# A change to a kernel

A Trainium2 kernel in raw Bass. Each change is traced through the code before it is run; then its result is given, and at the end why.

## The inputs

From the reference program:

~~~python
D_MODEL = 1024
BATCH = 1
SEQ = 256
DEPTH = 1
HEAD_DIM = 64
N_Q_HEADS = 8
N_KV_HEADS = 2
Q_PER_KV = N_Q_HEADS // N_KV_HEADS
ATTN_WIDTH = N_Q_HEADS * HEAD_DIM
KV_WIDTH = N_KV_HEADS * HEAD_DIM
WINDOW = 128
ATTN_BLOCK = WINDOW
ROPE_THETA = 10000.0
CONV_WIDTH = D_MODEL - ATTN_WIDTH
CONV_K = 3
IN_PROJ_WIDTH = ATTN_WIDTH + 2 * KV_WIDTH + 3 * CONV_WIDTH
SPLITS = (ATTN_WIDTH, ATTN_WIDTH + KV_WIDTH, ATTN_WIDTH + 2 * KV_WIDTH,
          ATTN_WIDTH + 2 * KV_WIDTH + CONV_WIDTH, ATTN_WIDTH + 2 * KV_WIDTH + 2 * CONV_WIDTH)
PEER_HEADS = 8
PEER_KEYS = 128
PEER_EXPERTS = PEER_KEYS * PEER_KEYS
PEER_TOPK = 16
PEER_QDIM = 256
PEER_HALF = PEER_QDIM // 2
PEER_CHUNK = 128
N_MOD = 6
EPS = 1e-6
NEG = -1e30
N_META = 16
S5_WIDTH = D_MODEL // 2
S5_GROUP = 16
S5_GROUPS = S5_WIDTH // S5_GROUP
S5_STATE = 64
DT_MIN = 1e-3
DT_MAX = 1e-1
M_HEADS = 4
M_DK = D_MODEL // 8
M_DV = D_MODEL // 4
M_QK_WIDTH = M_HEADS * M_DK
M_V_WIDTH = M_HEADS * M_DV
M_CHUNK = 64
def setup_inputs(seed=0):
    out = dict(first_inputs(seed))
    for name, value in second_inputs(seed + 1).items():
        if name != "x":
            out[name + "_2"] = value
    return out
def setup_inputs(seed=0):
    import zlib
    import numpy as np
    out = dict(_drawn_inputs(seed))
    spreads = {}
    factors = {'norm1_g': 6.857,
     'q_norm_g': 8.0,
     'k_norm_g': 8.0,
     'sinks': 64.0,
     'attn_out_g': 8.0,
     'conv_out_g': 8.0,
     'norm2_g': 8.0,
     'peer_wq': 3.906,
     'peer_subkeys': 3.933,
     'peer_u': 4.337,
     'peer_v': 3.873,
     'qk_conv_b_2': 8.0,
     's5_lambda_re_2': 64.0,
     's5_lambda_im_2': 58.248,
     's5_log_dt_2': 60.952,
     's5_b_re_2': 64.0,
     's5_b_im_2': 64.0,
     's5_c_re_2': 64.0,
     's5_c_im_2': 64.0,
     'm_norm_g_2': 7.803,
     'ln1_b_2': 2.681,
     'b_up_2': 4.607,
     'ln2_b_2': 2.759}
    for name, (base, spread) in spreads.items():
        noise = np.random.default_rng([zlib.crc32(name.encode()), seed]).standard_normal(out[name].shape)
        drawn = base * np.exp(spread * noise) if base else spread * noise
        out[name] = __import__('jax').numpy.asarray(drawn.astype(out[name].dtype))
    for name, factor in factors.items():
        out[name] = (out[name] * factor).astype(out[name].dtype)
    return out
~~~

## The kernel

This version passes the check below. Parts that the changes do not touch are left out, as marked.

~~~python
from contextlib import ExitStack
import math
import numpy as np
import concourse.bass as bass
from concourse import mybir
ALU = mybir.AluOpType
ACT = mybir.ActivationFunctionType
F32 = mybir.dt.float32
U32 = mybir.dt.uint32
I32 = mybir.dt.int32
X = mybir.AxisListType.X
P = 128
D = 1024
KD = D // P
SEQ = 256
TT = SEQ // P
META = 16
LEN = META + SEQ
HD = 64
NQ, NKV = 8, 2
QPK = NQ // NKV
AW = NQ * HD
QKW = (NQ + NKV) * HD
CW = D - AW
CT = CW // P
THETA = 10000.0
EPS = 1e-6
LN_EPS = 1e-5
NEG = -1e30
HEADS, KEYS, TOPK = 8, 128, 16
HP = 2 * HEADS
S5G, S5H, S5P = 32, 16, 64
SI = S5G * S5P // P
MH, DK, DV = 4, 128, 256
FF = 4 * D
ALPHA = 2.0 ** 0.25
LOWEST = -3.0e38
TWO_PI = 2.0 * math.pi
C1 = 6.28125
C2 = float(np.float32(np.round((TWO_PI - C1) * 2.0 ** 22) / 2.0 ** 22))
C3 = TWO_PI - C1 - C2
PI_IN = 3.1415925
RING = 3
CHUNK = 4096
GW = 12
STEPS = 8
NR = 6
ACC = 4
ROUTE = 2 * TOPK
EXPERTS = HEADS * TOPK
H2_BANK = (6, 0)
SUM_BANK = 2
WQ_AT = {4: 8, 6: 9, 8: 10, 10: 11, 20: 12, 24: 13, 28: 14, 32: 15}
SCORE_AT = {12: 2, 34: 3}
PACK = [("c", KD), ("conv_w", 3 * CT), ("conv_g", CT), ("b_uqk", 12), ("qk_w", 32), ("qk_b", 8),
        ("lam_re", SI), ("lam_im", SI), ("s5_d", 4), ("b_up", FF // P)]
PACK_AT, PACK_W = {}, 0
for _name, _w in PACK:
    PACK_AT[_name] = (PACK_W, PACK_W + _w)
    PACK_W += _w
U0, Q0, K0, V0, O0, IF0, GS0, GM0 = 0, 512, 1024, 1536, 2560, 3584, 3592, 4616
def plan():
    chunks, groups = [], []
    def add(name, w, c, n, k0=0, kt=KD, gs=()):
        chunks.append((name, w, k0, kt, c, n))
        groups.append(list(gs))
    def ada(lo, hi):
        for i in range(lo, hi):
            add("ada", "ada_w", 512 * i, 512, gs=[("ada", i)])
    ada(0, 4)
    add("in1", "w_in", 0, 512, gs=[("q1", t) for t in range(TT)])
    add("in1", "w_in", 512, 256, gs=[("kv1", t) for t in range(TT)])
    for j, nm in enumerate(("cb", "cc", "cu")):
        add("in1", "w_in", 768 + 512 * j, 512, gs=[(nm, m) for m in range(4)])
    ada(4, 12)
    for n in range(2):
        add("out1", "w_out", 512 * n, 512, gs=[("out1", TT * n + t) for t in range(TT)])
    for n in range(4):
        add("wq", "peer_wq", 512 * n, 512, gs=[("wq", 4 * n + m) for m in range(4)])
    by_tile = [(nm + str(t), m) for t in range(TT) for nm in ("u", "q2", "k2") for m in range(4)]
    for nm, c in (("u", U0), ("q2", Q0), ("k2", K0)):
        add("in2", "w_in_2", c, 512, gs=by_tile if nm == "k2" else [])
    for n in range(2):
        add("in2", "w_in_2", V0 + 512 * n, 512, gs=[("v2", 3 * n + t) for t in range(3)])
    for nm, c in (("o2", O0), ("gs", GS0), ("gm", GM0)):
        for n in range(2):
            add("in2", "w_in_2", c + 512 * n, 512, gs=[(nm, TT * n + t) for t in range(TT)])
    for n in range(2):
        add("glu", "s5_w_glu_2", D * n, D, kt=4, gs=[("glu", 4 * n + i) for i in range(4)])
    for n in range(2):
        add("mo", "m_w_out_2", 512 * n, 512, gs=[("mo", TT * n + t) for t in range(TT)])
# ... lines 92 to 98 left out
CHUNKS, GROUPS = plan()
LAST_USE = {i: gs[-1] for i, gs in enumerate(GROUPS) if gs}
LAST_WQ = max(i for i, c in enumerate(CHUNKS) if c[0] == "wq")
for _i, _nm in enumerate(("u1", "q21", "k21")):
    LAST_USE[LAST_WQ + 1 + _i] = (_nm, 3)
NARROW = {("wq", _i): (0, 1) for _i in range(8, HP)}
for _i in range(4):
    NARROW.update({("u0", _i): (6, 7), ("q20", _i): (6, 7), ("k20", _i): (0, 1)})
GROUP_BANK, GROUP_USE = {}, {}
# ... lines 108 to 117 left out
def build(nc, T, out):
    with ExitStack() as ctx:
        def sb(name, shape, dt=F32):
            return ctx.enter_context(nc.sbuf_tensor(name, shape, dt))
        def sem(name):
            return ctx.enter_context(nc.semaphore(name))
        def over(ap, axis, n):
            ap = ap.unsqueeze(axis)
            shape = list(ap.shape)
            shape[axis] = n
            return ap.broadcast_to(shape)
        ring = sb("weight_ring", [P, RING, CHUNK])
        xres = sb("xres", [P, TT, D])
        featT = sb("featT", [P, KD, LEN])
        hbuf = sb("hbuf", [P, TT, D])
        modr = sb("modr", [P, 6 * D])
        wk = sb("work", [P, 8704])
        G = sb("gathered", [P, GW * D])
# ... lines 136 to 141 left out
        iota_t = sb("iota_t", [P, LEN])
        iota16 = sb("iota16", [P, TOPK])
        zeros = sb("zeros", [P, P])
        rope_t = sb("rope_t", [P, 4, TT, HD // 2])
        inv_freq = sb("inv_freq", [P, HD // 2])
        uT = sb("uT", [P, 4, LEN])
        expert_idx = sb("expert_idx", [P, 2, ROUTE], U32)
        expert_gate = sb("expert_gate", [P, 2, ROUTE])
        bn = sb("bn", [P, TT, 2, 6])
        mv = sb("mean_var", [P, TT + 1, 2])
        dots = sb("dots", [P, TOPK])
        gel = sb("gel", [P, TOPK])
        wgt = sb("wgt", [P, TOPK])
        st = sb("stats", [P, 96])
        pos_i = sb("pos_i", [P, TT], I32)
# ... lines 157 to 162 left out
        psum = ctx.enter_context(nc.psum_tensor("psum", [P, 8, 512], F32))
        def pk(name):
            a, b = PACK_AT[name]
            return pack[:, a:b]
# ... lines 167 to 169 left out
        S = G[:, 3840:4864].rearrange("p (j k) -> p j k", j=QPK)
# ... lines 171 to 179 left out
        rp = wk[:, 2304:3584].rearrange("p (n a b) -> p n a b", n=2, b=HD // 2)
        A1, A2, attn_g = vec[:, 0:D], vec[:, D:2 * D], vec[:, 2 * D:2 * D + AW]
        qg, kg = vec[:, 2560:2624], vec[:, 2624:2688]
        sinks = vec[:, 2688:2696]
        shift1, scale1, gate1, shift2, scale2, gate2 = (modr[:, D * i:D * (i + 1)] for i in range(6))
        qpT = wk[:, 0:4096].rearrange("p (a t) -> p a t", a=HP)
        skT = wk[:, 4096:6144].rearrange("p (a k) -> p a k", a=HP)
        rt = wk[:, 6144:8704]
        cand = rt[:, 512:1024].rearrange("p (h n) -> p h n", h=2)
        onehot = rt[:, 1024:1536]
        vals = rt[:, 1536:1600].rearrange("p (a k) -> p a k", a=4)
        ids_u = rt[:, 1600:1664].bitcast(U32).rearrange("p (a k) -> p a k", a=4)
        ids_f = rt[:, 1664:1728].rearrange("p (h s k) -> p h s k", s=2, k=TOPK)
        top = rt[:, 1728:1760].rearrange("p (h k) -> p h k", h=2)
        pos_u = rt[:, 1760:1792].bitcast(U32).rearrange("p (h k) -> p h k", h=2)
        ab_u = rt[:, 1792:1856].bitcast(U32).rearrange("p (s n) -> p s n", s=2)
        ab_f = rt[:, 1856:1920].rearrange("p (s n) -> p s n", s=2)
        pick = rt[:, 1920:1984].rearrange("p (s n) -> p s n", s=2)
        rsm = rt[:, 1984:1988]
        sc = wk[:, 0:4096].rearrange("p (b t a k) -> p b t a k", b=4, t=TT, a=4)
        rows = G[:, :].rearrange("p (s n) -> p s n", s=NR)
        h2_rows = [psum[:, b:b + 2, :].rearrange("p b n -> p (b n)") for b in H2_BANK]
        diag = modr[:, 0:D].rearrange("p (s n) -> p s n", s=8)
        peer_out = modr[:, D:2 * D]
        ln0_g, ln0_b = vec[:, 0:D], vec[:, D:2 * D]
        xmeta = wk[0:META, 4096:5120]
        bc_raw = wk[:, 5120:6144].rearrange("p (s i h) -> p s i h", s=4, i=SI)
        bb = wk[:, 6144:7168].rearrange("p (s i h) -> p s i h", s=4, i=SI)
        bd = wk[:, 7168:8192].rearrange("p (s n) -> p s n", s=2)
        s5c = wk[:, 8192:8448].rearrange("p (s i) -> p s i", s=16)
        s5k = wk[:, 8448:8464].bitcast(I32)
        turn_b = [mask[:, :, :].rearrange("p b (i n) -> p (b i) n", n=16),
                  rope_t[:, :, :, :].rearrange("p a t (i n) -> p (a t i) n", n=16)]
        turn_ang_a = wk[:, 0:544].rearrange("p (s i n) -> p s i n", s=2, i=SI)
        turn_ang_b = wk[:, 544:1056].rearrange("p (s i n) -> p s i n", s=2, i=SI)
        turn_k = wk[:, 1056:1328].bitcast(I32).rearrange("p (i n) -> p i n", i=SI)
        turn_kf = wk[:, 1328:1600].rearrange("p (i n) -> p i n", i=SI)
        turn_raw = wk[:, 1600:1872].rearrange("p (i n) -> p i n", i=SI)
        turn_a = modr[:, 4248:4792].rearrange("p (s i n) -> p s i n", s=2, i=SI)
        bdT = modr[:, 0:1024].rearrange("p (s q n) -> p s q n", s=2, q=4)
        cd = modr[:, 1024:2048].rearrange("p (s i n) -> p s i n", s=2, i=SI)
# ... lines 221 to 223 left out
        vtok = G[:, 0:3072].rearrange("p (t n) -> p t n", t=3)
        otok = G[:, 3072:5120].rearrange("p (t n) -> p t n", t=TT)
        gs = G[:, 5120:7168].rearrange("p (t n) -> p t n", t=TT)
        gm = G[:, 7168:9216].rearrange("p (t n) -> p t n", t=TT)
        qkT = G[:, 9216:11392].rearrange("p (m n) -> p m n", m=8)
        row_b = G[0:MH, 11392:12208].rearrange("p (s n) -> p s n", s=3)
        QW = 4 * LEN
        s5t = [wk[:, QW * i:QW * (i + 1)].rearrange("p (i n) -> p i n", i=4) for i in range(8)]
        PT = wk[:, 0:3072].rearrange("p (b h n) -> p b h n", b=3, h=MH)
        hm = wk[:, 3072:5120].rearrange("p (t n) -> p t n", t=TT)
        tmp2 = wk[:, 5120:7168].rearrange("p (t n) -> p t n", t=TT)
        ffT = wk[:, 0:8192].rearrange("p (k n) -> p k n", k=FF // P)
        m_norm, ln1_g, ln1_b = vec[:, 0:D], vec[:, D:2 * D], vec[:, 2 * D:3 * D]
        ln2_g, ln2_b = modr[:, 0:D], modr[:, D:2 * D]
        fin = G[:, 0:2048].rearrange("p (t n) -> p t n", t=TT)
        ring_full = [sem(f"ring_full{i}") for i in range(RING)]
        bank_full = [sem(f"bank_full{i}") for i in range(8)]
        bank_free = [sem(f"bank_free{i}") for i in range(8)]
        turned = sem("turned")
        turn_read = sem("turn_read")
        row_full = [sem(f"row_full{i}") for i in range(NR)]
        slot_free = [sem(f"slot_free{i}") for i in range(NR)]
        S_ = {}
        def flag(name):
            if name not in S_:
                S_[name] = sem(name)
            return S_[name]
        def group_wait(eng, name, i):
            g = (name, i)
            eng.wait_ge(bank_full[GROUP_BANK[g]], GROUP_USE[g] + 1)
        def bank_of(name, i):
            return psum[:, GROUP_BANK[(name, i)], :]
        def read_out(ins, name, i):
            ins.then_inc(bank_free[GROUP_BANK[(name, i)]], 1)
        block = ctx.enter_context(nc.Block())
        ss, sd, rs = (st[:, 2 * i:2 * i + 2] for i in range(3))
        qss, qrs = st[:, 12:32], st[:, 32:52]
        rmax, esink, den4 = st[:, 52:56], st[:, 56:60], st[:, 60:64]
        c_act = st[:, 64:72]
        eps_c, ln_eps_c = st[:, 72:73], st[:, 73:74]
        gcol = col2[:, 0:20]
        enm, dens, rden = col2[:, 20:28], col2[:, 28:36], col2[:, 36:44]
# ... lines 266 to 277 left out
        turns += [("m", t, 0) for t in range(TT)]
        turns += [("h2", t, q) for t in range(TT) for q in range(2)]
        turns += [("sc", t, b) for b in range(STEPS // TT) for t in range(TT)]
        turns += [("meta", 0, q) for q in range(2)]
        turns += [("h0", t, q) for t in range(TT) for q in range(2)]
        turns += [("if", c, 0) for c in range(2)] + [("bd", c, 0) for c in range(2)]
        turns += [("ga", 0, 0), ("den", 0, 0)]
        for nm in ("hm", "mix", "hb"):
            turns += [(nm, t, q) for t in range(TT) for q in range(2)]
        turn_no = {u: n for n, u in enumerate(turns)}
        def turn_bank(*u):
            return psum[:, 4 + turn_no[u] % 2, :]
        def turn_wait(eng, *u):
            eng.wait_ge(turned, turn_no[u] + 1)
        def turn_read_wait(eng, *u):
            eng.wait_ge(turn_read, turn_no[u] + 1)
        def read_wait(eng, name, i):
            g = (name, i)
            eng.wait_ge(bank_free[GROUP_BANK[g]], GROUP_USE[g] + 1)
        def summed_wait(eng, t):
            e = EXPERTS * (t + 1) - 1
            eng.wait_ge(slot_free[e % NR], e // NR + 1)
        def tile_range(t):
            return (0 if t == 0 else META + P), META + (t + 1) * P
        def rowvec(name, lo, hi):
            return T[name][lo:hi].partition_broadcast(P)
        @block.sync
        def _(sp):
            for c, (_, w, k0, kt, col, n) in enumerate(CHUNKS):
                if c >= RING:
                    if c - RING in LAST_USE:
                        group_wait(sp, *LAST_USE[c - RING])
                    else:
                        sp.wait_ge(flag("down_used"), c - RING - (len(CHUNKS) - 8) + 1)
                dst = ring[:, c % RING, 0:kt * n].rearrange("p (k n) -> p k n", k=kt)
                src = T[w].rearrange("(k p) n -> p k n", p=P)[:, k0:k0 + kt, col:col + n]
                sp.dma_start(dst, src).then_inc(ring_full[c % RING], 16)
                if c == LAST_WQ + RING:
                    turn_read_wait(sp, "sc", TT - 1, 3)
                    for dst, name in ((ln0_g, "ln0_g_2"), (ln0_b, "ln0_b_2")):
                        sp.dma_start(dst, rowvec(name, 0, D)).then_inc(flag("in_ln0"), 16)
                    sp.dma_start(xmeta, T["meta_tokens_2"]).then_inc(flag("in_ln0"), 16)
# ... lines 320 to 333 left out
        def _(pool):
# ... lines 335 to 337 left out
            pool.memset(mask[:, :, :], 0.0)
            pool.memset(causal[:, :], 1.0)
            pool.iota(iota_t[:, :], [[1, LEN]], base=0, channel_multiplier=0,
                      allow_small_or_imprecise_dtypes=True)
            pool.iota(iota16[:, :], [[1, TOPK]], base=0, channel_multiplier=0,
                      allow_small_or_imprecise_dtypes=True)
            for j in range(HD // 2):
                pool.memset(inv_freq[:, j:j + 1], float(np.float32(THETA) ** np.float32(-2.0 * j / HD)))
            pool.drain()
            pool.affine_select(out=ident[:, :], in_=ident[:, :], compare_op=ALU.not_equal, fill=1.0,
                               base=0, pattern=[[-1, P]], channel_multiplier=1)
            pool.affine_select(out=mask[:, 0, :], in_=mask[:, 0, :], compare_op=ALU.is_gt, fill=NEG,
                               base=0, pattern=[[1, P]], channel_multiplier=-1)
            pool.affine_select(out=mask[:, 1, :], in_=mask[:, 1, :], compare_op=ALU.is_ge, fill=NEG,
                               base=0, pattern=[[-1, P]], channel_multiplier=1)
            pool.affine_select(out=causal[:, :], in_=causal[:, :], compare_op=ALU.is_ge, fill=0.0,
                               base=0, pattern=[[1, P]], channel_multiplier=-1)
            pool.memset(eps_c, EPS)
            pool.memset(ln_eps_c, LN_EPS)
            pool.drain().then_inc(flag("consts"), 1)
            for e in range(TT * EXPERTS):
                r, k, slot = e // ROUTE, e % ROUTE, e % NR
                if k == 0:
                    pool.wait_ge(flag("idx_ready"), r + 1)
                if e >= NR:
                    pool.wait_ge(slot_free[slot], e // NR)
                pool.indirect_dma_start(
                    rows[:, slot, :], None, T["peer_uv"],
                    bass.IndirectOffsetOnAxis(ap=expert_idx[:, r % 2, k:k + 1], axis=0),
                ).then_inc(row_full[slot], 16)
            for t in range(3):
                for n in range(2):
                    read_wait(pool, "v2", 3 * n + t)
            pool.wait_ge(flag("in_bias2"), 64)
            pool.tensor_tensor(vtok[0:META, 0, :], vtok[0:META, 0, :], vec[0:META, 0:D], ALU.add)
            pool.tensor_tensor(vtok[:, 1:3, :], vtok[:, 1:3, :], over(vec[:, 0:D], 1, TT),
                               ALU.add).then_inc(flag("v_ready"), 1)
            for i, (nm, dst) in enumerate((("o2", otok), ("gs", gs), ("gm", gm))):
                for j in range(2 * TT):
                    read_wait(pool, nm, j)
                pool.tensor_tensor(dst, dst, over(vec[:, D * (i + 1):D * (i + 2)], 1, TT),
                                   ALU.add).then_inc(flag("gate_biased"), 1)
            pool.drain()
            pool.dma_start(m_norm, rowvec("m_norm_g_2", 0, D)).then_inc(flag("in_ln1"), 16)
            pool.dma_start(ln1_g, rowvec("ln1_g_2", 0, D)).then_inc(flag("in_ln1"), 16)
            pool.dma_start(ln1_b, rowvec("ln1_b_2", 0, D)).then_inc(flag("in_ln1"), 16)
            pool.wait_ge(flag("glu_read"), 1)
            pool.dma_start(ln2_g, rowvec("ln2_g_2", 0, D)).then_inc(flag("in_ln2"), 16)
            pool.dma_start(ln2_b, rowvec("ln2_b_2", 0, D)).then_inc(flag("in_ln2"), 16)
        @block.tensor
        def _(pe):
            used = [0]
            def begin_turn(*u):
                if turn_no[u] >= 2:
                    pe.wait_ge(turn_read, turn_no[u] - 1)
                return turn_bank(*u)
            def transpose_tile(name, t, src, rows_=P, ready=None):
                for q in range(2):
                    bank = begin_turn(name, t, q)
                    if ready and q == 0:
                        pe.wait_ge(*ready)
                    for j in range(4):
                        k = 4 * q + j
                        last = pe.transpose(bank[:, j * rows_:(j + 1) * rows_],
                                            src[:, k * P:(k + 1) * P], ident[0:rows_, 0:rows_])
                    last.then_inc(turned, 1)
            def next_chunk():
                c = used[0]
                used[0] += 1
                pe.wait_ge(ring_full[c % RING], 16 * (c // RING + 1))
                kt, n = CHUNKS[c][3], CHUNKS[c][5]
                return ring[:, c % RING, 0:kt * n].rearrange("p (k n) -> p k n", k=kt)
            def group(name, i, lhs, rhs, kt, m, n):
                bank, use = GROUP_BANK[(name, i)], GROUP_USE[(name, i)]
                if use:
                    pe.wait_ge(bank_free[bank], use)
                for k in range(kt):
                    last = pe.matmul(psum[0:m, bank, 0:n], lhs(k), rhs(k),
                                     start=(k == 0), stop=(k == kt - 1))
                last.then_inc(bank_full[bank], 1)
            def by_token(name, i, t, w, src, n=512, col=0, kt=KD, base=0, m=P):
                group(name, i, lambda k: src[:, k, base + t * P:base + t * P + m],
                      lambda k: w[:, k, col:col + n], kt, m, n)
            def by_feature(name, i, w, m, lo, hi):
                group(name, i, lambda k: w[:, k, m * P:(m + 1) * P], lambda k: featT[:, k, lo:hi],
                      KD, P, hi - lo)
            def ada(i):
                w = next_chunk()
                group("ada", i, lambda k: crep[:, k, :], lambda k: w[:, k, :], KD, P, 512)
            pe.wait_ge(flag("crep_ready"), 1)
            pe.wait_ge(flag("consts"), 1)
            for i in range(4):
                ada(i)
            def tile_by_tile(name, src, ready, products, turn=None, before=None):
                w = {}
                units = 1 if turn else 2
                def tile(t):
                    if turn:
                        turn(t)
                    else:
                        transpose_tile(name, t, src[:, t, :], ready=(flag(ready), t + 1))
# ... lines 439 to 450 left out
            def two_chunks(nm):
                return [(nm, lambda t: t, 512), (nm, lambda t: TT + t, 512)]
# ... lines 453 to 525 left out
            def turn_attention(t):
                bank = begin_turn("m", t, 0)
                pe.wait_ge(flag("attn_normed"), t + 1)
                for j in range(4):
                    last = pe.transpose(bank[:, j * P:(j + 1) * P], attn[:, t, j * P:(j + 1) * P],
                                        ident[:, :])
                last.then_inc(turned, 1)
            tile_by_tile("m", None, None, two_chunks("out1"), turn=turn_attention,
                         before="conv_merged")
            def score_step(b):
                for a in range(4 * b, 4 * b + 4):
                    read_wait(pe, "wq", a)
                for t in range(TT):
                    bank = begin_turn("sc", t, b)
                    for j in range(4):
                        last = pe.matmul(bank[:, j * KEYS:(j + 1) * KEYS],
                                         qpT[:, 4 * b + j, t * P:(t + 1) * P], skT[:, 4 * b + j, :],
                                         start=True, stop=True)
                    last.then_inc(turned, 1)
            first_chunk("h2", "h2_ready", "wq")
            pe.wait_ge(flag("in_sk"), 16)
            score_step(0)
            w = next_chunk()
            for m in range(4):
                by_feature("wq", 4 + m, w, m, 0, SEQ)
            score_step(1)
            def sum_expert(e):
                slot = e % NR
                pe.wait_ge(flag("diag_full"), e + 1)
                for half in range(2):
                    mm = pe.matmul(psum[:, SUM_BANK + half, :], diag[:, e % 8, :],
                                   rows[:, slot, D + 512 * half:D + 512 * (half + 1)],
                                   start=(e % EXPERTS == 0), stop=(e % EXPERTS == EXPERTS - 1))
                    mm.then_inc((flag("diag_free"), slot_free[slot])[half], 1)
            in2_chunks = {}
            def tile_columns(nm, t):
                if t == 0:
                    in2_chunks[nm] = next_chunk()
                lo, hi = tile_range(t)
                for m in range(4):
                    by_feature(nm + str(t), m, in2_chunks[nm], m, lo, hi)
            for m in range(4, 8):
                read_wait(pe, "wq", m)
            wq_w = {}
            for e in range(EXPERTS):
                sum_expert(e)
                if e in WQ_AT:
                    a = WQ_AT[e]
                    if a % 4 == 0:
                        wq_w[a // 4] = next_chunk()
                    by_feature("wq", a, wq_w[a // 4], a % 4, 0, SEQ)
                if e in SCORE_AT:
                    score_step(SCORE_AT[e])
            pe.wait_ge(flag("sum_read"), 1)
            for e in range(EXPERTS):
                sum_expert(EXPERTS + e)
                if e == 40:
                    transpose_tile("meta", 0, xmeta, rows_=META, ready=(flag("meta_ready"), 1))
# ... lines 584 to 627 left out
            def s5_out(q):
                pe.wait_ge(flag("state_ready"), q + 1)
                for i in range(4):
                    for c in range(2):
                        last = pe.matmul(psum[32 * i:32 * i + 32, 6, 0:SEQ], cd[:, c, 4 * q + i, :],
                                         s5t[4 + c][:, i, META:LEN], start=(c == 0), stop=(c == 1))
                last.then_inc(flag("y_full"), 1)
# ... lines 635 to 664 left out
            def glu(z, n, w):
                for t in range(TT):
                    by_token("glu", 4 * z + 2 * n + t, t, w, gyT, col=512 * n, kt=4)
            pe.wait_ge(flag("gy_ready"), 4)
            w = next_chunk()
# ... lines 670 to 689 left out
            def key_tiles(t):
                return [(b, META if b == 0 else P) for b in range(t + 2)]
# ... lines 692 to 724 left out
            for n in range(8):
                w = next_chunk()
                pe.wait_ge(flag("ff_ready"), n + 1)
                for t in range(TT):
                    for half in range(2):
                        for k in range(4):
                            last = pe.matmul(psum[:, 4 + 2 * t + half, :],
                                             ffT[:, 4 * n + k, t * P:(t + 1) * P],
                                             w[:, k, 512 * half:512 * (half + 1)],
                                             start=(n == 0 and k == 0), stop=(n == 7 and k == 3))
                    if n == 7 and t == 0:
# ... lines 736 to 738 left out
        def _(act):
            def load(dst, src, name):
                act.dma_start(dst, src).then_inc(flag(name), 16)
# ... lines 742 to 751 left out
            def root(dst, src, n, eps, name):
                act.activation(dst, src, ACT.Sqrt, scale=1.0 / n, bias=eps).then_inc(flag(name), 1)
            def row_root(src, t, scratch, n, name):
                act.activation(scratch, src, ACT.Square, accum_out=ss[:, t:t + 1])
                act.drain()
                root(sd[:, t:t + 1], ss[:, t:t + 1], n, eps_c, name)
                act.drain()
# ... lines 759 to 763 left out
            act.activation(rope_t[:, 0:2, :, :], rope_t[:, 0:2, :, :], ACT.Sin).then_inc(
                flag("rope_tab"), 1)
            def read_turn(dst, src, *u, func=None, **kw):
                turn_wait(act, *u)
                ins = act.activation(dst, src, func, **kw) if func else act.copy(dst, src)
                ins.then_inc(turn_read, 1)
            def to_features(name, t, lo, width=P):
                for q in range(2):
                    src = turn_bank(name, t, q)[:, 0:4 * width].rearrange("p (j n) -> p j n", j=4)
                    read_turn(featT[:, 4 * q:4 * q + 4, lo:lo + width], src, name, t, q)
            def read_group(dst, name, i, n=512, m=P, func=None, **kw):
                group_wait(act, name, i)
                src = bank_of(name, i)[0:m, 0:n]
                ins = act.activation(dst, src, func, **kw) if func else act.copy(dst, src)
                read_out(ins, name, i)
# ... lines 779 to 803 left out
            def read_attention(t):
                src = turn_bank("m", t, 0).rearrange("p (j n) -> p j n", j=4)
                read_turn(featT[:, 0:4, t * P:(t + 1) * P], src, "m", t, 0)
# ... lines 807 to 826 left out
            def keep_rows(t):
                act.wait_ge(flag("h2_ready"), t + 1)
                act.copy(h2_rows[t], hbuf[:, t, :]).then_inc(flag("h2_kept"), 1)
            def read_scores(b):
                turn_wait(act, "sc", TT - 1, b)
                for t in range(TT):
                    src = turn_bank("sc", t, b).rearrange("p (a k) -> p a k", a=4)
                    read_turn(sc[:, b, t, :, :], src, "sc", t, b)
            def softmax_exp(r):
                act.wait_ge(flag("top_shifted"), r + 1)
                act.activation(top, top, ACT.Exp).then_inc(flag("top_exp"), 1)
# ... lines 838 to 840 left out
                if a == 3:
                    read_scores(0)
            softmax_exp(0)
            read_scores(1)
            def turn_tables():
                act.wait_ge(flag("turn_args"), 1)
                act.activation(turn_a, turn_ang_a, ACT.Sin)
                act.activation(turn_b[0], turn_ang_b[:, 0, :, :], ACT.Sin)
                act.activation(turn_b[1], turn_ang_b[:, 1, :, :], ACT.Sin).then_inc(flag("turn_tab"), 1)
            def weigh_expert(e):
                r, k, col = e // ROUTE, e % ROUTE, e % TOPK
                act.wait_ge(flag("dot_ready"), e + 1)
                act.activation(gel[:, col:col + 1], dots[:, col:col + 1], ACT.Gelu_apprx_tanh)
                act.drain()
                if k == 0:
                    act.wait_ge(flag("gate_ready"), r + 1)
                act.activation(wgt[:, col:col + 1], gel[:, col:col + 1], ACT.Copy,
                               scale=expert_gate[:, r % 2, k:k + 1])
                act.drain()
                if e >= 8:
                    act.wait_ge(flag("diag_free"), e - 7)
                act.activation(diag[:, e % 8, :], ident[:, :], ACT.Copy,
                               scale=wgt[:, col:col + 1]).then_inc(flag("diag_full"), 1)
            def ln_root(t, name, rows_=P, at=None):
                act.wait_ge(flag(name + "_var"), t + 1)
                at = t if at is None else at
                act.activation(sd[0:rows_, t:t + 1], mv[0:rows_, at, 1:2], ACT.Sqrt,
                               bias=ln_eps_c[0:rows_, :]).then_inc(flag(name + "_sd"), 1)
            def read_columns(nm, t, m):
                lo, hi = tile_range(t)
                if nm == "u":
                    dst = uT[:, m, lo:hi]
                else:
                    dst = qk_in[:, (0 if nm == "q2" else 4) + m, 3 + lo:3 + hi]
                at = 4 * ("u", "q2", "k2").index(nm) + m
                group_wait(act, nm + str(t), m)
                read_out(act.activation(dst, bank_of(nm + str(t), m)[:, 0:hi - lo], ACT.Identity,
                                        bias=pk("b_uqk")[:, at:at + 1]), nm + str(t), m)
            for e in range(EXPERTS):
                weigh_expert(e)
                if e - 1 in WQ_AT:
# ... lines 882 to 885 left out
                if e == 40:
                    keep_rows(1)
                if e % ROUTE == 12:
                    softmax_exp(e // ROUTE + 1)
            for e in range(EXPERTS):
                weigh_expert(EXPERTS + e)
                if e == 26:
                    act.wait_ge(flag("me_var"), 1)
# ... lines 894 to 901 left out
                if e in (61, 63, 65, 67):
                    read_columns("q2", 0, (e - 61) // 2)
                if e % ROUTE == 12 and e < 3 * ROUTE:
                    softmax_exp(4 + e // ROUTE + 1)
                if e == 76:
                    act.wait_ge(flag("in_dt"), 16)
# ... lines 908 to 931 left out
            def s5_read(q):
                if q:
                    act.wait_ge(flag("state_ready"), q)
                for i in range(4):
                    for c in range(2):
                        act.wait_ge(flag("bu_full"), 8 * q + 2 * i + c + 1)
                        act.copy(s5t[6 + c][:, i, :], psum[:, 6 + c, 0:LEN]).then_inc(flag("bu_read"), 1)
            def gelu_y(q):
                act.wait_ge(flag("y_read"), q + 1)
                act.activation(gyT[:, q, :], gyT[:, q, :], ACT.Gelu_apprx_tanh).then_inc(
                    flag("gy_ready"), 1)
            def read_tokens(name, dst):
                for n in range(2):
                    for t in range(TT):
                        read_group(dst[:, t, 512 * n:512 * (n + 1)], name, TT * n + t)
# ... lines 947 to 983 left out
            def read_glu(z):
                for n in range(2):
                    for t in range(TT):
                        dst = (xres, tmp2)[z][:, t, 512 * n:512 * (n + 1)]
                        read_group(dst, "glu", 4 * z + 2 * n + t, func=(None, ACT.Sigmoid)[z])
            read_glu(0)
            read_turn(dens, turn_bank("den", 0, 0)[:, 0:2 * MH], "den", 0, 0)
# ... lines 991 to 1008 left out
        def _(dve):
            def tt(o, a, b, op):
                return dve.tensor_tensor(o, a, b, op)
            def ts(o, a, s1, s2=None, op0=ALU.mult, op1=None):
                if op1 is None:
                    return dve.tensor_scalar(o, a, s1, None, op0)
                return dve.tensor_scalar(o, a, s1, s2, op0, op1)
            def stt(o, a, s, b, op0=ALU.mult, op1=ALU.add):
                return dve.scalar_tensor_tensor(out=o, in0=a, scalar=s, in1=b, op0=op0, op1=op1)
            def reduced_rest(dst, k_f, quarter=0):
                stt(dst, k_f, -C2, dst)
                dve.drain()
                stt(dst, k_f, -C3, dst)
                dve.drain()
                ts(dst, dst, 0.5 * math.pi * quarter, PI_IN, ALU.add, ALU.min)
                dve.drain()
                return ts(dst, dst, -PI_IN, None, ALU.max)
            def reduce_angle(dst, ang, k_i, k_f, quarter=0):
                ts(k_i, ang, 1.0 / TWO_PI, 0.25 * quarter, ALU.mult, ALU.add)
                dve.drain()
                dve.tensor_copy(k_f, k_i)
                dve.drain()
                stt(dst, k_f, -C1, ang)
                dve.drain()
                return reduced_rest(dst, k_f, quarter)
            def inverse_root(name, t, rows_=P):
                dve.wait_ge(flag(name + "_sd"), t + 1)
                dve.reciprocal(rs[0:rows_, t:t + 1], sd[0:rows_, t:t + 1])
                dve.drain()
# ... lines 1038 to 1052 left out
            def add_mod(i):
                group_wait(dve, "ada", i)
                if i == 0:
                    dve.wait_ge(flag("in_mod"), 16)
                if i == 4:
                    dve.wait_ge(flag("in_mod2"), 16)
                sl = modr[:, 512 * i:512 * (i + 1)]
                read_out(tt(sl, sl, bank_of("ada", i), ALU.add), "ada", i)
# ... lines 1061 to 1070 left out
            def modulated(t, gain, shift, name):
                stt(hbuf[:, t, :], xres[:, t, :], rs[:, t:t + 1], gain, ALU.mult, ALU.mult)
                dve.drain()
                tt(hbuf[:, t, :], hbuf[:, t, :], shift, ALU.add).then_inc(flag(name), 1)
# ... lines 1075 to 1136 left out
            def merge_convolution():
                turn_read_wait(dve, "css", 0, 0)
                dve.reciprocal(css, css)
                dve.drain()
                for m in range(CT):
                    last = stt(featT[:, CT + m, 0:SEQ], cy[:, m, :], pk("conv_g")[:, m:m + 1], css,
                               ALU.mult, ALU.mult)
                last.then_inc(flag("conv_merged"), 1)
            def attention_norm(t):
                inverse_root("at", t)
                if t == 0:
                    dve.wait_ge(flag("in_vec2"), 32)
                stt(attn[:, t, :], attn[:, t, :], rs[:, t:t + 1], attn_g, ALU.mult,
                    ALU.mult).then_inc(flag("attn_normed"), 1)
# ... lines 1151 to 1205 left out
            def route_piece(r, i):
# ... lines 1207 to 1223 left out
                elif i == 5:
                    v4 = vals.rearrange("p (h s) k -> p h s k", s=2)
                    c4 = cand.rearrange("p h (a b) -> p h a b", a=TOPK)
                    tt(c4, over(v4[:, :, 0, :], 3, TOPK), over(v4[:, :, 1, :], 2, TOPK), ALU.add)
                    dve.tensor_copy(ids_f.rearrange("p h s k -> p (h s) k"), ids_u)
                elif i == 6:
# ... lines 1230 to 1244 left out
                elif i == 11:
                    tt(top, top, over(rsm[:, 0:2], 2, TOPK),
                       ALU.subtract).then_inc(flag("top_shifted"), 1)
                    pf = pos_u.rearrange("p h k -> p (h k)")
                    ts(ab_u[:, 0, :], pf, 4, None, ALU.logical_shift_right)
                    ts(ab_u[:, 1, :], pf, TOPK - 1, None, ALU.bitwise_and)
                elif i == 12:
                    dve.tensor_copy(ab_f, ab_u)
                elif i in (13, 16):
                    oh = onehot.rearrange("p (n a) -> p n a", a=TOPK)
                    tt(oh, over(ab_f[:, (i - 13) // 3, :], 2, TOPK), over(iota16[:, :], 1, ROUTE),
                       ALU.is_equal)
                elif i in (14, 17):
                    oh4 = onehot.rearrange("p (h j a) -> p h j a", h=2, a=TOPK)
                    tt(oh4, oh4, over(ids_f[:, :, (i - 14) // 3, :], 2, TOPK), ALU.mult)
                elif i in (15, 18):
                    oh = onehot.rearrange("p (n a) -> p n a", a=TOPK)
                    dve.tensor_reduce(pick[:, (i - 15) // 3, :], oh, X, ALU.add)
                elif i == 19:
                    stt(expert_idx[:, r % 2, :], pick[:, 0, :], float(KEYS),
                        pick[:, 1, :]).then_inc(flag("idx_ready"), 1)
                    dve.wait_ge(flag("top_exp"), r + 1)
                    dve.tensor_reduce(rsm[:, 2:4], top, X, ALU.add)
                elif i == 20:
                    dve.reciprocal(rsm[:, 2:4], rsm[:, 2:4])
                elif i == 21:
                    tt(expert_gate[:, r % 2, :].rearrange("p (h k) -> p h k", h=2), top,
                       over(rsm[:, 2:4], 2, TOPK), ALU.mult).then_inc(flag("gate_ready"), 1)
            ROUTE_PIECES = 22
            def dot_expert(e):
                slot, col, t = e % NR, e % TOPK, e // EXPERTS
                if e % EXPERTS == 0:
                    dve.wait_ge(flag("h2_kept"), t + 1)
                dve.wait_ge(row_full[slot], 16 * (e // NR + 1))
                dve.tensor_tensor_reduce(rows[:, slot, 0:D], rows[:, slot, 0:D], h2_rows[t], 1.0,
                                         0.0, ALU.mult, ALU.add, dots[:, col:col + 1])
                dve.drain().then_inc(flag("dot_ready"), 1)
                r, k = e // ROUTE, e % ROUTE
                if r + 1 < STEPS and k < ROUTE_PIECES:
                    route_piece(r + 1, k)
            for i in range(ROUTE_PIECES):
                route_piece(0, i)
                dve.drain()
            def variance(src, t, name, rows_=P, at=None):
                at = t if at is None else at
                if src is not None:
                    for half in range(2):
                        dve.bn_stats(bn[0:rows_, t, half, :], src[:, 512 * half:512 * (half + 1)])
                dve.drain()
                dve.bn_aggr(mv[0:rows_, at, :], bn[0:rows_, t, :, :]).then_inc(flag(name + "_var"), 1)
            def normalise(dst, src, t, g, b, name, ready=None, rows_=P, at=None):
                at = t if at is None else at
                dve.drain()
                stt(dst, src, mv[0:rows_, at, 0:1], g, ALU.subtract, ALU.mult)
                inverse_root(name, t, rows_)
                last = stt(dst, dst, rs[0:rows_, t:t + 1], b)
                if ready:
                    last.then_inc(flag(ready), 1)
            def read_sum(t):
                summed_wait(dve, t)
                for half in range(2):
                    sl = slice(512 * half, 512 * (half + 1))
                    last = tt(peer_out[:, sl], psum[:, SUM_BANK + half, :], gate2[:, sl], ALU.mult)
                last.then_inc(flag("sum_read"), 1)
            def second_input(t):
                dve.drain()
                tt(xres[:, t, :], xres[:, t, :], peer_out, ALU.add)
                dve.drain()
                variance(xres[:, t, :], t, "l0")
                normalise(hbuf[:, t, :], xres[:, t, :], t, ln0_g, ln0_b, "l0", "h0_ready")
            def first_tile_input(i):
                if i == 0:
                    tt(xres[:, 0, :], xres[:, 0, :], peer_out, ALU.add)
                elif i == 1:
                    dve.wait_ge(flag("in_ln0"), 48)
                    for half in range(2):
                        dve.bn_stats(bn[0:META, 1, half, :], xmeta[:, 512 * half:512 * (half + 1)])
                elif i == 2:
                    for half in range(2):
                        dve.bn_stats(bn[:, 0, half, :], xres[:, 0, 512 * half:512 * (half + 1)])
                    dve.bn_aggr(mv[0:META, TT, :], bn[0:META, 1, :, :]).then_inc(flag("me_var"), 1)
                elif i == 3:
# ... lines 1327 to 1355 left out
            def s5_factors():
# ... lines 1357 to 1361 left out
                dve.drain()
                ts(lbr, lbr, -1.0, None, ALU.add)
                dve.drain()
                tt(ta, lbr, lre, ALU.mult)
# ... lines 1366 to 1393 left out
            def s5_matrices():
# ... lines 1395 to 1407 left out
                dve.drain().then_inc(flag("bd_ready"), 1)
            for e in range(EXPERTS):
                dot_expert(e)
            for e in range(EXPERTS):
                dot_expert(EXPERTS + e)
                if e == 1:
                    read_sum(0)
# ... lines 1415 to 1441 left out
                def prod(o, ca, cb):
                    tt(o.rearrange("p i (a b) -> p i a b", b=16), over(turn_a[:, ca, r, :], 3, 16),
                       over(turn_b[cb][:, r, :], 2, 17), ALU.mult)
# ... lines 1445 to 1480 left out
            def s5_y(q):
                dve.wait_ge(flag("y_full"), q + 1)
                stt(gyT[:, q, :], uT[:, q, META:LEN], pk("s5_d")[:, q:q + 1],
                    psum[:, 6, 0:SEQ]).then_inc(flag("y_read"), 1)
# ... lines 1485 to 1528 left out
            for p_ in parts:
                last = ts(p_, p_, 0.0, None, ALU.min)
            last.then_inc(flag("E_args"), 1)
            dve.wait_ge(flag("E_exp"), 1)
# ... lines 1533 to 1590 left out
            for t in range(TT):
# ... lines 1592 to 1598 left out
                dve.drain().then_inc(flag("mix_ready"), 1)
            def residual(src, t, half):
                sl = slice(512 * half, 512 * (half + 1))
                last = stt(xres[:, t, sl], hbuf[:, t, sl], ALPHA, src)
                dve.drain()
                dve.bn_stats(bn[:, t, half, :], xres[:, t, sl])
                return last
            for t in range(TT):
                for n in range(2):
                    i = TT * n + t
                    group_wait(dve, "wo", i)
                    read_out(residual(bank_of("wo", i), t, n), "wo", i)
                variance(None, t, "l1")
                normalise(hbuf[:, t, :], xres[:, t, :], t, ln1_g, ln1_b, "l1", "hb_ready")
            for n in range(8):
# ... lines 1614 to 1619 left out
            for t in range(TT):
                dve.wait_ge(*((flag("down_first"), 1) if t == 0 else (flag("down_used"), 8)))
                for half in range(2):
                    residual(psum[:, 4 + 2 * t + half, :], t, half)
                variance(None, t, "l2")
                normalise(fin[:, t, :], xres[:, t, :], t, ln2_g, ln2_b, "l2", "fin_ready")
def kernel(**inputs):
    import concourse.bacc as _bacc
    from concourse.bass_utils import run_bass_kernel_spmd as _run
    A = {n: np.ascontiguousarray(a) for n, a in inputs.items()}
    def cols(v, n):
        return v.reshape(n, P).T
    def state(a):
        return np.moveaxis(a.reshape((SI, P) + a.shape[2:]), 0, 1)
    b_in, w_in2 = A["b_in_2"].reshape(-1), A["w_in_2"][0]
    given = {
        "c": cols(A["c"].reshape(-1), KD),
        "conv_w": np.moveaxis(A["conv_w"][0].reshape(3, CT, P), 2, 0).reshape(P, -1),
        "conv_g": cols(A["conv_out_g"].reshape(-1), CT),
        "b_uqk": cols(b_in[U0:V0], 12),
        "qk_w": np.moveaxis(A["qk_conv_w_2"][0].reshape(4, 8, P), 2, 0).reshape(P, -1),
        "qk_b": cols(A["qk_conv_b_2"].reshape(-1), 8),
        "lam_re": state(A["s5_lambda_re_2"][0]),
        "lam_im": state(A["s5_lambda_im_2"][0]),
        "s5_d": cols(A["s5_d_2"].reshape(-1), 4),
        "b_up": cols(A["b_up_2"].reshape(-1), FF // P),
    }
    c_re, c_im = (np.swapaxes(A[n][0], 1, 2) for n in ("s5_c_re_2", "s5_c_im_2"))
    host = {
        "pack": np.concatenate([given[n] for n, _ in PACK], axis=1),
        "positions": A["positions"].reshape(TT, P).T,
        "x": A["x"].reshape(SEQ, D),
        "subkeys": np.moveaxis(A["peer_subkeys"][0].reshape(HP, KEYS, P), 2, 0),
        "w_if": np.moveaxis(w_in2[:, IF0:IF0 + 2 * MH].reshape(KD, P, 2 * MH), 1, 0),
        "b_if": b_in[IF0:IF0 + 2 * MH].reshape(2, MH).T,
        "log_dt": np.repeat(A["s5_log_dt_2"].reshape(SI, 2).T, S5P, axis=0),
        "s5_bc": np.stack([state(A["s5_b_re_2"][0]), state(A["s5_b_im_2"][0]), state(c_re),
                           state(c_im)], axis=1),
        "meta_tokens_2": A["meta_tokens_2"],
    }
    host["peer_uv"] = np.concatenate([A["peer_u"][0], A["peer_v"][0]], axis=1)
    for n in ("ada_w", "w_in", "w_out", "peer_wq", "w_in_2", "s5_w_glu_2",
              "m_w_out_2", "w_o_2", "w_up_2", "w_down_2"):
        host[n] = A[n][0]
    for n in ("ada_b", "norm1_g", "norm2_g", "q_norm_g", "k_norm_g", "sinks", "attn_out_g", "b_in_2",
              "m_norm_g_2", "ln0_g_2", "ln0_b_2", "ln1_g_2", "ln1_b_2", "ln2_g_2", "ln2_b_2"):
        host[n] = A[n].reshape(-1)
    nc = _bacc.Bacc("TRN2", target_bir_lowering=False, num_devices=1)
    arrays, T = {}, {}
    for n, a in host.items():
        a = np.ascontiguousarray(a)
        arrays[f"in_{n}_dram"] = a
        T[n] = nc.dram_tensor(f"in_{n}_dram", a.shape, mybir.dt.from_np(a.dtype),
                              kind="ExternalInput").ap()
    out = nc.dram_tensor("out_0_dram", (SEQ, D), F32, kind="ExternalOutput").ap()
    build(nc, T, out)
    r = _run(nc, [arrays], core_ids=[0])
    return r.results[0]["out_0_dram"].reshape(1, SEQ, D)
~~~

## The check

Each version is built for the chip and then run in the instruction-level simulator with its race detector on. The run must end, and the outputs must be finite and agree with the reference within bounds. A version can fail by a data race, a semaphore race, a deadlock, NaN or inf, wrong values, a read of memory that it has not written, or a refusal by the build. The simulator fills memory that was never written with NaN and refuses most reads of bytes that still belong to an earlier tile.

## Change 1, to the kernel above

~~~diff
--- before.py
+++ after.py
@@ -44,7 +44,8 @@
 CHUNK = 4096
 GW = 12
 STEPS = 8
-NR = 6
+NU = 5
+NV = 7
 ACC = 4
 ROUTE = 2 * TOPK
 EXPERTS = HEADS * TOPK
@@ -197,7 +198,8 @@
         pick = rt[:, 1920:1984].rearrange("p (s n) -> p s n", s=2)
         rsm = rt[:, 1984:1988]
         sc = wk[:, 0:4096].rearrange("p (b t a k) -> p b t a k", b=4, t=TT, a=4)
-        rows = G[:, :].rearrange("p (s n) -> p s n", s=NR)
+        rows = G[:, :].rearrange("p (s n) -> p s n", s=NU + NV)
+        u_rows, v_rows = rows[:, 0:NU, :], rows[:, NU:NU + NV, :]
         h2_rows = [psum[:, b:b + 2, :].rearrange("p b n -> p (b n)") for b in H2_BANK]
         diag = modr[:, 0:D].rearrange("p (s n) -> p s n", s=8)
         peer_out = modr[:, D:2 * D]
@@ -241,8 +243,9 @@
         bank_free = [sem(f"bank_free{i}") for i in range(8)]
         turned = sem("turned")
         turn_read = sem("turn_read")
-        row_full = [sem(f"row_full{i}") for i in range(NR)]
-        slot_free = [sem(f"slot_free{i}") for i in range(NR)]
+        u_full = [sem(f"u_full{i}") for i in range(NU)]
+        v_full = [sem(f"v_full{i}") for i in range(NV)]
+        v_free = [sem(f"v_free{i}") for i in range(NV)]
         S_ = {}
         def flag(name):
             if name not in S_:
@@ -296,7 +299,7 @@
             eng.wait_ge(bank_free[GROUP_BANK[g]], GROUP_USE[g] + 1)
         def summed_wait(eng, t):
             e = EXPERTS * (t + 1) - 1
-            eng.wait_ge(slot_free[e % NR], e // NR + 1)
+            eng.wait_ge(v_free[e % NV], e // NV + 1)
         def tile_range(t):
             return (0 if t == 0 else META + P), META + (t + 1) * P
         def rowvec(name, lo, hi):
@@ -355,16 +358,29 @@
             pool.memset(eps_c, EPS)
             pool.memset(ln_eps_c, LN_EPS)
             pool.drain().then_inc(flag("consts"), 1)
-            for e in range(TT * EXPERTS):
-                r, k, slot = e // ROUTE, e % ROUTE, e % NR
+            def gather_u(e):
+                r, k, slot = e // ROUTE, e % ROUTE, e % NU
                 if k == 0:
                     pool.wait_ge(flag("idx_ready"), r + 1)
-                if e >= NR:
-                    pool.wait_ge(slot_free[slot], e // NR)
+                if e >= NU:
+                    pool.wait_ge(flag("dot_ready"), e - NU + 1)
                 pool.indirect_dma_start(
-                    rows[:, slot, :], None, T["peer_uv"],
+                    u_rows[:, slot, :], None, T["peer_u"],
                     bass.IndirectOffsetOnAxis(ap=expert_idx[:, r % 2, k:k + 1], axis=0),
-                ).then_inc(row_full[slot], 16)
+                ).then_inc(u_full[slot], 16)
+            def gather_v(e):
+                r, k, slot = e // ROUTE, e % ROUTE, e % NV
+                if e >= NV:
+                    pool.wait_ge(v_free[slot], e // NV)
+                pool.indirect_dma_start(
+                    v_rows[:, slot, :], None, T["peer_v"],
+                    bass.IndirectOffsetOnAxis(ap=expert_idx[:, r % 2, k:k + 1], axis=0),
+                ).then_inc(v_full[slot], 16)
+            gather_u(0)
+            for e in range(TT * EXPERTS):
+                if e + 1 < TT * EXPERTS:
+                    gather_u(e + 1)
+                gather_v(e)
             for t in range(3):
                 for n in range(2):
                     read_wait(pool, "v2", 3 * n + t)
@@ -550,13 +566,14 @@
                 by_feature("wq", 4 + m, w, m, 0, SEQ)
             score_step(1)
             def sum_expert(e):
-                slot = e % NR
+                slot = e % NV
+                pe.wait_ge(v_full[slot], 16 * (e // NV + 1))
                 pe.wait_ge(flag("diag_full"), e + 1)
                 for half in range(2):
                     mm = pe.matmul(psum[:, SUM_BANK + half, :], diag[:, e % 8, :],
-                                   rows[:, slot, D + 512 * half:D + 512 * (half + 1)],
+                                   v_rows[:, slot, 512 * half:512 * (half + 1)],
                                    start=(e % EXPERTS == 0), stop=(e % EXPERTS == EXPERTS - 1))
-                    mm.then_inc((flag("diag_free"), slot_free[slot])[half], 1)
+                    mm.then_inc((flag("diag_free"), v_free[slot])[half], 1)
             in2_chunks = {}
             def tile_columns(nm, t):
                 if t == 0:
@@ -1272,11 +1289,11 @@
                        over(rsm[:, 2:4], 2, TOPK), ALU.mult).then_inc(flag("gate_ready"), 1)
             ROUTE_PIECES = 22
             def dot_expert(e):
-                slot, col, t = e % NR, e % TOPK, e // EXPERTS
+                slot, col, t = e % NU, e % TOPK, e // EXPERTS
                 if e % EXPERTS == 0:
                     dve.wait_ge(flag("h2_kept"), t + 1)
-                dve.wait_ge(row_full[slot], 16 * (e // NR + 1))
-                dve.tensor_tensor_reduce(rows[:, slot, 0:D], rows[:, slot, 0:D], h2_rows[t], 1.0,
+                dve.wait_ge(u_full[slot], 16 * (e // NU + 1))
+                dve.tensor_tensor_reduce(u_rows[:, slot, :], u_rows[:, slot, :], h2_rows[t], 1.0,
                                          0.0, ALU.mult, ALU.add, dots[:, col:col + 1])
                 dve.drain().then_inc(flag("dot_ready"), 1)
                 r, k = e // ROUTE, e % ROUTE
@@ -1657,8 +1674,7 @@
                            state(c_im)], axis=1),
         "meta_tokens_2": A["meta_tokens_2"],
     }
-    host["peer_uv"] = np.concatenate([A["peer_u"][0], A["peer_v"][0]], axis=1)
-    for n in ("ada_w", "w_in", "w_out", "peer_wq", "w_in_2", "s5_w_glu_2",
+    for n in ("ada_w", "w_in", "w_out", "peer_wq", "peer_u", "peer_v", "w_in_2", "s5_w_glu_2",
               "m_w_out_2", "w_o_2", "w_up_2", "w_down_2"):
         host[n] = A[n][0]
     for n in ("ada_b", "norm1_g", "norm2_g", "q_norm_g", "k_norm_g", "sinks", "attn_out_g", "b_in_2",
~~~

### Trace

1. Hunks in order.
- Constants: `NR = 6` becomes `NU = 5`, `NV = 7`.
- Views: `rows` splits G into 12 slots of 1024 fp32; `u_rows` takes slots 0-4, `v_rows` slots 5-11.
- Semaphores: `row_full` and `slot_free` (12) become `u_full`, `v_full`, `v_free` (19).
- `summed_wait` uses `v_free[e % NV]`.
- Pool: one gather per expert becomes `gather_u(e + 1)` then `gather_v(e)`, with a new wait on `dot_ready`.
- PE: `sum_expert` gains a `v_full` wait and reads `v_rows`.
- DVE: `dot_expert` waits `u_full` and works on `u_rows`.
- Host: `peer_uv` goes; `peer_u` and `peer_v` are passed with `A[n][0]`.

2. Shapes and space. G is `[P, GW * D]`, 12288 columns; 12 slots give n = 1024. `u_rows` covers columns 0:5120 and `v_rows` 5120:12288, so they are disjoint and no SBUF is added. Each DRAM table is (16384, 1024), the old concatenated halves. The destination slice is `[P, 1024]`, and the offset column is unchanged. The matmul moving slice `v_rows[:, slot, 512*half:512*(half+1)]` is 512 wide, one bank. The reduce has one SBUF and one PSUM tensor input as before. These operands are legal.

3. Semaphore total. Seven are added: 3 ring, 16 bank, 2 turn and 19 row semaphores make 40, plus the flags. The printed flags number roughly a hundred, well below 256; some flags are in lines left out.

4. First gathers. Pool issues u0 after `idx_ready >= 1`, then u1, v0, u2, v1, and so on. `gather_v` has no `idx_ready` wait; is its index always written? `gather_u(e)` precedes `gather_v(e)` in the Pool program, and the first u of each round waits `idx_ready >= r + 1` on that same sequencer. For e = 32, u32 waits `idx_ready >= 2` and is issued before v31 and v32. Indices are present. The first gathers cover all of G under the same `idx_ready >= 1` that the first six had, so earlier tenants of G get the same ordering.

5. u slot reuse. `gather_u(5)` waits `dot_ready >= 1`, slot 0; `dve.drain().then_inc(flag("dot_ready"), 1)` follows the reduce that reads and writes slot 0. `gather_u(128)`, slot 3, waits 124, so dot 123 (slot 3) has finished. `gather_u(255)`, slot 0, waits 251, meaning dot 250 (slot 0). DVE waits `16 * (e // NU + 1)`: 16 for e = 0, 32 for e = 5, 832 for e = 255. Each slot has only one gather in flight, since the next is behind a dot that waited for the full count; no mixed completions.

6. v slot reuse. `gather_v(7)` waits `v_free[0] >= 1`, incremented by the second half-matmul of sum 0. The Trainium skill's TensorE page states that matmuls start and complete in program order, so the first half is also done. `gather_v(255)`: slot 3, wait 36; prior users of slot 3 are 3, 10, ..., 248, which is 36. PE waits `16 * 37` for e = 255. `summed_wait(0)`: e = 127, slot 1, value 19; users 1, 8, ..., 127 number 19. `summed_wait(1)`: slot 3, value 37, correct.

7. Does the index buffer get overwritten while a lagging `gather_v` reads it? Round r's indices are written in `dot_expert(32(r-1)+19)` over round r-2. Take r = 2: the write is in dot 51, over the buffer read by v0 to v31. Dot 51 waited for u51, issued after v49. v38 waited for `v_free` of sum 31, and sum 31 waited `v_full` of v31. So v31 completed before v38 was issued, before u51, before the write. Earlier v gathers close the same way, v30 through v37. Round 0's u gathers are complete because DVE waited on each. This chain does not use issue order as completion order.

8. The old joint slot also limited DVE's lead over ACT. Is `dots` with 16 columns safe now? Dot e waits u(e), issued after v(e-2), which waited sum(e-9), which waited `diag_full >= e-8`, so weigh(e-9) finished. Writing column e % 16 needs weigh(e-16), which is earlier on ACT with a drain. The `v_free` bound therefore still carries over to u. `expert_gate` for round 2 is written in dot 53; its last round-0 reader is weigh 31, while weigh 44 is known done. `gel`, `wgt` and `diag` are on ACT with `diag_free` as before.

9. `top`: the next route's rewrite comes after piece 19 of the previous route waited `top_exp`, and the ACT exponential waits `top_shifted`. The middle of `route_piece` is left out but its waits do not change.

10. Can the gather order deadlock? u32 stands before v31 and waits `idx_ready >= 2`, set in dot 19. Dot 19 needs u19. Its piece waits `top_exp` only after that increment; that exponential comes at weigh 12, needing diag slot of sum 4 and therefore v4. All are issued earlier. At `read_sum(0)` DVE stands after dot 129 waiting for sum 127. v127 is behind u128, which waits `idx_ready >= 5` (set in dot 115) and `dot_ready >= 124`; both are past. u129's wait is 125. Sum 128 waits `sum_read`, which DVE then gives. The last trip issues v255 alone, after u255. PE's interleaved `wq` work after sum e needs ACT reads at weigh e+1, whose dot needs u(e+1): issued before v(e). No cycle in the printed lines.

11. PSUM. `h2_rows[0]` in banks 6, 7 is read by dots through 127. PE work in the second half comes after `sum_expert(128)`, hence after `diag_full >= 129` and dot 128. `keep_rows(1)` at weigh 40 writes banks 0, 1, which DVE reads only after `h2_kept >= 2`. DVE's changed lead does not open a bank conflict here.

12. After the experts, `vtok` and `otok` overlap u slots and `gs`, `gm`, `qkT` overlap v slots. The printed Pool additions wait on v2 and o2 reads. Token groups on PE follow sum 255 as far as the printed lines show; sum 255 implies dot 255 and every earlier sum, so both regions are dead. The exact placement of those groups, and `first_tile_input` and `turn` in part, are left out; no verdict is built on them.

13. Weighing. The riskiest new access is `gather_v` reading `expert_idx[:, r % 2]` without DVE waiting for it directly. `pool.wait_ge(v_free[slot], e // NV)` closes it, since it forces round r-2's v gathers to be complete before u51 and its like are issued; the same wait bounds DVE's lead below 16. No fault was found, so the forecast is a pass, with remaining doubt in the left-out lines.

Verdict before the run: it passes the check (chance of passing: 90 in 100).

### Result

The version failed with a data race.

~~~text
RaceCondition: Single-core race (core 0)
WRITE(modr) without proper synchronization with prior op READ(modr) which is PE instruction #554, but this WRITE is only synchronized with PE instructions through #553.
Prior Instruction I-3021 :  PE Matmult out=[dt.float32@psum_set+1536:[[4096, 128], [1, 512]]] in=[dt.float32@gathered_set+11776:[[12288, 128], [1, 512]], dt.float32@modr_set+640:[[6144, 128], [1, 128]]] start_tensor_calc=False stop_tensor_calc=False tile_size=(128, 128) tile_position=(0, 0)  update:S[v_free6]++1
Current Instruction I-5664 : ACT Activation wait:S[diag_free]>=14 out=[dt.float32@modr_set+640:[[6144, 128], [1, 128]]] in=[dt.float32@ident_set:[[128, 128], [1, 128]], 0, dt.float32@wgt_set+5:[[16, 128], [1, 1]], 0] func=ActivationFunctionType.Copy  update:S[diag_full]++1
~~~

## Trying a fix

ACT's `diag` write for e = 21 (slot 21 % 8 = 5, `modr` column 640) waits `diag_free` >= 14 and can overtake PE #554, the second half-matmul of sum 13, which still reads that slot and increments `v_free6`. `diag_free` is incremented only by the first half, #553. Before the change, gather 21 waited for the second half of sum 15, which covered this through dot 21. Now u21 follows v19 in Pool's program, and v19 waits only for sum 12: the new gather loop, with `NV = 7`, removed the cover. A repair must order ACT behind the second half of sum e - 8. Swapping the two increments would expose `v_rows` instead. Waiting for the first half of sum e - 7 suffices, since matmuls complete in order.

~~~diff
--- before.py
+++ after.py
@@ -876,5 +876,5 @@
                 act.drain()
                 if e >= 8:
-                    act.wait_ge(flag("diag_free"), e - 7)
+                    act.wait_ge(flag("diag_free"), e - 6)
                 act.activation(diag[:, e % 8, :], ident[:, :], ACT.Copy,
                                scale=wgt[:, col:col + 1]).then_inc(flag("diag_full"), 1)
~~~

For e = 21 the wait becomes 15, the first half of sum 14, which stands after #554; for e = 8 it is 2, behind both halves of sum 0. Sum e - 7 needs only weigh e - 7, and the old gather already forced sum e - 6 before weigh e, so a new deadlock is unlikely. `v_free` keeps its place and counts. The remaining risk is another ordering in left-out lines that leaned on the old joint slot. Chance of passing: 84 in 100.

The patched version passed the check.

The run confirms that the race is gone and no other check fails; the patched version was not run on a chip. The patch adds slightly more order than needed: sum e - 7's first half must finish too. Raising `diag_free` at the second half, with ACT's wait back at `e - 7` and `v_rows` reuse following that count, would avoid this. "Sum e - 7 needs only weigh e - 7" is false: `sum_expert` also waits on `v_full`.

## Why change 1 failed

By the code, a slot is free only when its last reader has finished, and here that is the second half-matmul. The Trainium skill's TensorE page has matmuls finish in program order, so a first half's completion covers earlier sums, not its own second half. The old joint slot hid this early signal. The ordering gap is real, but whether ACT's write would land before that read on a chip is unclear (not run).

The trace in hindsight. Step 8 went wrong: "`gel`, `wgt` and `diag` are on ACT with `diag_free` as before." It assumed that `diag_free` by itself protects the slot, without asking which half raises it. The same step had already derived the sum(e-9) bound; compared with the sum(e-8) that an 8-slot ring needs, it is one short, while the old `slot_free` chain gave e-6.

Step 6 noted that the second half implies the first for `v_free`, but never tried the reverse for `diag_free`. Step 11 covered PSUM only, and step 13's bound of 16 suits `dots`, not the 8 slots of `diag`. Step 7 holds: its "v30 through v37" means that v37's wait for sum 30 shows v30 complete, as v38's wait for sum 31 does for v31. Step 3's "roughly a hundred" printed flags is too high, since the printed lines name between fifty and sixty; its conclusion for the printed code, well below 256, still holds.

To carry over. When a change splits or loosens a buffer's reuse wait, list every other buffer that wait bounded indirectly, and check that the wait left on each one covers its last reader, by that reader's own signal or by that of a later instruction that completes after it, comparing the new lead with the ring depth (here e-9 against e-8).
